# A change to a kernel

A Trainium2 kernel in raw Bass. Each change is traced through the code before it is run; then its result is given, and at the end why.

## The inputs

From the reference program:

~~~python
D_MODEL = 1024
BATCH = 1
SEQ = 128
DEPTH = 2
DEC_BATCH = 1
DEC_SEQ = 1024
PAST_LEN = 128
GRID_W = 64
N_MIXERS = 2
N_DIFF_LAYERS = (DEPTH + 1) // 2
N_GQA_LAYERS = DEPTH // 2
DIFF_HEADS = 8
DIFF_HEAD_DIM = 64
DIFF_WIDTH = DIFF_HEADS * 2 * DIFF_HEAD_DIM
GQA_HEADS = 16
GQA_KV_HEADS = 4
GQA_GROUP = GQA_HEADS // GQA_KV_HEADS
GQA_HEAD_DIM = 64
GQA_Q_WIDTH = GQA_HEADS * GQA_HEAD_DIM
GQA_KV_WIDTH = GQA_KV_HEADS * GQA_HEAD_DIM
ROPE_DIM = 64
ROPE_THETA = 10000.0
D_FF = 2816
CONV_WIDTH = 3
Q_BLOCK = 128
NORM_EPS = 1e-6
N_MOD = 6
kernel_name = "hybrid_diffattn_gqa_convffn_dit_step"
_drawn_inputs = setup_inputs
def setup_inputs(seed: int = 0) -> dict:
    key = jax.random.key(seed)
    ks = jax.random.split(key, 25)
    nrm = lambda k, shape: jax.random.normal(k, shape, jnp.float32)
    dh2 = 2 * DIFF_HEAD_DIM
    return {
        "x_prompt": nrm(ks[0], (BATCH, SEQ, D_MODEL)),
        "x_sample": nrm(ks[1], (DEC_BATCH, DEC_SEQ, D_MODEL)),
        "cache_k_diff": nrm(ks[2], (DEC_BATCH, N_DIFF_LAYERS, DIFF_HEADS, PAST_LEN, dh2)),
        "cache_v_diff": nrm(ks[3], (DEC_BATCH, N_DIFF_LAYERS, DIFF_HEADS, PAST_LEN, dh2)),
        "cache_k_gqa": nrm(ks[4], (DEC_BATCH, N_GQA_LAYERS, GQA_KV_HEADS, PAST_LEN, GQA_HEAD_DIM)),
        "cache_v_gqa": nrm(ks[5], (DEC_BATCH, N_GQA_LAYERS, GQA_KV_HEADS, PAST_LEN, GQA_HEAD_DIM)),
        "c": nrm(ks[6], (DEC_BATCH, D_MODEL)),
        "c_ctx": nrm(ks[7], (D_MODEL,)),
        "mod_w": nrm(ks[8], (DEPTH, D_MODEL, N_MOD * D_MODEL)) * D_MODEL ** -0.5,
        "mod_b": nrm(ks[9], (DEPTH, N_MOD * D_MODEL)) * 0.02,
        "norm_attn": 1.0 + 0.05 * nrm(ks[10], (DEPTH, D_MODEL)),
        "norm_ffn": 1.0 + 0.05 * nrm(ks[11], (DEPTH, D_MODEL)),
        "w_qkv_diff": nrm(ks[12], (N_DIFF_LAYERS, D_MODEL, 3 * DIFF_WIDTH)) * D_MODEL ** -0.5,
        "w_o_diff": nrm(ks[13], (N_DIFF_LAYERS, DIFF_WIDTH, D_MODEL)) * DIFF_WIDTH ** -0.5,
        "lambda_diff": 0.1 * nrm(ks[14], (N_DIFF_LAYERS, 4, DIFF_HEAD_DIM)),
        "subln_diff": 1.0 + 0.05 * nrm(ks[15], (N_DIFF_LAYERS, dh2)),
        "w_qkv_gqa": nrm(ks[16], (N_GQA_LAYERS, D_MODEL, GQA_Q_WIDTH + 2 * GQA_KV_WIDTH)) * D_MODEL ** -0.5,
        "w_o_gqa": nrm(ks[17], (N_GQA_LAYERS, GQA_Q_WIDTH, D_MODEL)) * GQA_Q_WIDTH ** -0.5,
        "q_norm_gqa": 1.0 + 0.05 * nrm(ks[18], (N_GQA_LAYERS, GQA_HEAD_DIM)),
        "k_norm_gqa": 1.0 + 0.05 * nrm(ks[19], (N_GQA_LAYERS, GQA_HEAD_DIM)),
        "w_up": nrm(ks[20], (DEPTH, D_MODEL, 2 * D_FF)) * D_MODEL ** -0.5,
        "conv_w": nrm(ks[21], (DEPTH, CONV_WIDTH, 2 * D_FF)) * CONV_WIDTH ** -0.5,
        "conv_b": nrm(ks[22], (DEPTH, 2 * D_FF)) * 0.02,
        "w_down": nrm(ks[23], (DEPTH, D_FF, D_MODEL)) * D_FF ** -0.5,
        "final_norm": 1.0 + 0.05 * nrm(ks[24], (D_MODEL,)),
    }
def setup_inputs(seed=0):
    import zlib
    import numpy as np
    out = dict(_drawn_inputs(seed))
    spreads = {}
    factors = {'cache_k_gqa': 5.487, 'cache_v_gqa': 5.064, 'q_norm_gqa': 8.0, 'conv_b': 3.801}
    for name, (base, spread) in spreads.items():
        noise = np.random.default_rng([zlib.crc32(name.encode()), seed]).standard_normal(out[name].shape)
        drawn = base * np.exp(spread * noise) if base else spread * noise
        out[name] = __import__('jax').numpy.asarray(drawn.astype(out[name].dtype))
    for name, factor in factors.items():
        out[name] = (out[name] * factor).astype(out[name].dtype)
    return out
~~~

## The kernel

This version passes the check below. Parts that the changes do not touch are left out, as marked.

~~~python
from collections import namedtuple
from contextlib import ExitStack
import numpy as np
import concourse.bass as bass
from concourse import mybir
F32 = mybir.dt.float32
F32R = mybir.dt.float32r
ALU = mybir.AluOpType
ACT = mybir.ActivationFunctionType
AX = mybir.AxisListType
P = 128
D = 1024
# ... lines 13 to 22 left out
HEADS = 8
# ... lines 24 to 26 left out
QT = NS // P
# ... lines 28 to 45 left out
class Ring:
# ... lines 47 to 49 left out
        self.before, self.per_head, self.head = before, per_head, head
        self.index = 0 if head is None else head
    def bank(self, name):
        return WORK + (self.before + self.names[name]) % 2
    def earlier(self, name):
        return self.index * (self.per_head // 2) + (self.before + self.names[name]) // 2
    def done(self, name):
        return self.index * self.per_head + self.before + self.names[name] + 1
# ... lines 58 to 61 left out
    def wait_read(self, eng, free, name):
        eng.wait_ge(*self.read(free, name))
    def read(self, free, name):
        return free[self.bank(name)], self.earlier(name) + 1
# ... lines 66 to 83 left out
def build(nc, a):
# ... lines 85 to 87 left out
    with ctx:
        sb = lambda n, s, d=F32: ctx.enter_context(nc.sbuf_tensor(n, s, d))
        g.PS = ctx.enter_context(nc.psum_tensor("psum", [P, 8, 512], F32))
        g.ident = sb("ident", [P, P])
# ... lines 92 to 95 left out
        g.par = sb("par", [P, 5 * P])
        g.mod = sb("mod", [P, 2 * NMOD, 2])
        g.sc = sb("sc", [P, KC, 32])
        g.coef = sb("coef", [P, 4, KC, 2])
# ... lines 100 to 105 stand in the diff
        g.wl = sb("wl", [P, 2, KC, P], F32R)
        g.one = sb("one", [P, 1])
        g.oh_save = nc.dram_tensor("oh_save", [HEADS, P, T], F32, kind="Internal").ap()
        g.ol_save = nc.dram_tensor("ol_save", [HEADS, P, T], F32, kind="Internal").ap()
# ... lines 110 to 124 left out
def scope(g, name, sbufs, sems, shared=None, reused=False):
    s = ExitStack()
    held = {n: s.enter_context(g.nc.sbuf_tensor(f"{name}_{n}", shape, dt)) for n, (shape, dt) in sbufs.items()}
    for n in sems.split():
        if reused:
            held[n] = g.nc.alloc_semaphore(name=f"{name}_{n}")
        elif shared is None:
# ... lines 132 to 136 left out
    if reused:
# ... lines 138 to 146 left out
        last = product(pe, g.PS[:, bank, 0:NB], wh[:, k, :], wl[:, k, :], g.Hh[:, k, n * NB:(n + 1) * NB],
                       g.Hl[:, k, n * NB:(n + 1) * NB], k == 0, k == KC - 1)
# ... lines 149 to 162 left out
def first_out_weights_hi(g, act, b, layer, m):
    act.wait_ge((b.wo_in0, b.wo_in1)[m], 16 * OUT_DMAS[layer])
    act.activation(g.wh[:, m, :, :], g.wr[:, m, :, :], ACT.Copy).then_inc(b.wo_hi, 1)
def first_out_weights_lo(g, pool, b, m):
    pool.wait_ge(b.wo_hi, m + 1)
    pool.tensor_tensor(g.wl[:, m, :, :], g.wr[:, m, :, :], g.wh[:, m, :, :].bitcast(F32), ALU.subtract).then_inc(b.wo_lo, 1)
OUT_LOADS = 16 * 2 * (HEADS - 1)
def load_outputs(g, sp, b):
    for k in range(HEADS - 1):
        sp.dma_start(g.Hh[:, k, :].bitcast(F32), g.oh_save[k]).then_inc(b.o_in, 16)
        sp.dma_start(g.Hl[:, k, :].bitcast(F32), g.ol_save[k]).then_inc(b.o_in, 16)
def store_output(g, pool, b, h, p, last, y, start):
    t0, n = PAIRS[p]
    pieces = 2 * (len(PAIRS) * h + p)
    cols = slice(t0 * P, (t0 + n) * P)
    y = y[:, 0:n * P]
    if last:
        hi, lo = g.Hh[:, HEADS - 1, cols], g.Hl[:, HEADS - 1, cols]
    else:
        hi, lo = b.yh[:, 0:n * P], b.yl[:, 0:n * P]
        pool.wait_ge(b.y_out, 16 * pieces + 16)
    pool.tensor_tensor(hi, y, g.one[:, :].to_broadcast([P, n * P]), ALU.mult).then_inc(b.y_split, 1)
    pool.wait_ge(b.y_split, pieces + start + 1)
    pool.tensor_tensor(lo, y, hi.bitcast(F32), ALU.subtract).then_inc(b.y_split, 1)
    if not last:
        pool.wait_ge(b.y_split, pieces + start + 2)
        for save, part in ((g.oh_save, hi), (g.ol_save, lo)):
            pool.dma_start(save[bass.ds(h, 1), :, cols].rearrange("o p t -> (o p) t"), part.bitcast(F32)).then_inc(b.y_out, 16)
# ... lines 191 to 203 left out
class Norm:
    def __init__(self, g, b, index, which, order, stat_banks, full=None):
        self.g, self.b, self.index, self.which, self.order = g, b, index, which, order
# ... lines 207 to 213 left out
        self.full = full
# ... lines 215 to 230 left out
        done = sums_before(self.order, e)
# ... lines 232 to 245 left out
    def root(self, pool, n):
        pool.wait_ge(self.b.ms_d, self.n0 + n + 1)
        pool.tensor_tensor(self.b.r[:, n, :], self.b.ms[:, n, :], self.g.half[:, 0:3], ALU.pow).then_inc(self.b.r_d, 1)
    def spread(self, pe, n):
        pe.wait_ge(self.b.r_d, self.n0 + n + 1)
        for i in range(3):
            last = pe.matmul(self.g.PS[:, self.banks[n], i * P:(i + 1) * P], self.b.r[:, n, i:i + 1].to_broadcast([P, P]),
                             self.g.ident[:, :], start=True, stop=True)
        last.then_inc(self.b.bc, 1)
# ... lines 255 to 291 left out
        last = dve.tensor_tensor(
            g.mod[:, 16 * s:16 * s + 16, cond].rearrange("p (j k) -> p j k", j=4),
            src.rearrange("p (k j c) -> p c j k", k=4, j=4)[:, cond],
            g.par[:, PC_MB + 16 * s:PC_MB + 16 * s + 16].rearrange("p (j k) -> p j k", j=4), ALU.add)
# ... lines 296 to 301 left out
        last = dve.scalar_tensor_tensor(g.coef[:, i, :, cond], g.mod[:, sc:sc + KC, cond], 1.0, g.par[:, w:w + KC], ALU.add, ALU.mult)
    return last
def phase_input(g):
    nc, a, PS = g.nc, g.a, g.PS
# ... lines 306 to 317 left out
    with stack, nc.Block() as block:
        @block.sync
        def _(sp):
# ... lines 321 to 339 left out
            sp.dma_start(b.lrow[:, :, :].rearrange("p a d -> p (a d)"),
                         a.lambda_diff.rearrange("l a d -> (l a d)").partition_broadcast(P)).then_inc(b.lam_in, 16)
# ... lines 342 to 377 left out
        def _(pool):
            pool.memset(b.rows[:, :, :], 0.0).then_inc(b.zeroed, 1)
            pool.memset(g.ident[:, :], 0.0).then_inc(b.const, 1)
# ... lines 381 to 451 left out
        def _(dve):
# ... lines 453 to 466 left out
            def guard(n):
                dve.wait_ge(b.x_sq, 3 * n + 3)
                dve.tensor_scalar(b.ms[:, n, :], b.ss[:, 3 * n:3 * n + 3], 1.0 / D, EPS, ALU.mult, ALU.add).then_inc(b.ms_d, 1)
# ... lines 470 to 488 left out
def phase_trunk(g, layer):
    nc, PS = g.nc, g.PS
# ... lines 491 to 510 left out
    with stack, nc.Block() as block:
# ... lines 512 to 758 left out
        def _(dve):
            def conv(i, j, step):
# ... lines 761 to 765 left out
                if step == 0:
                    dve.wait_ge(b.up_out, 4 * i + j + 1)
                    dve.tensor_scalar(c, u[:, 0:PADT], tap(0), bias, ALU.mult, ALU.add).then_inc(b.conv, 1)
                else:
                    dve.wait_ge(b.conv, n + step)
                    dve.scalar_tensor_tensor(c, u[:, step:step + PADT], tap(step), c, ALU.mult, ALU.add).then_inc(b.conv, 1)
            def mult(i, j):
                dve.wait_ge(b.conv, 3 * (4 * i + j) + 3)
                dve.wait_ge(b.silu, 2 * i + j // 2 + 1)
                dve.tensor_tensor(b.c[:, j, :], b.c[:, j - 1, :], b.c[:, j, :], ALU.mult).then_inc(b.prod, 1)
# ... lines 776 to 849 left out
def phase_final(g):
    nc, a, PS = g.nc, g.a, g.PS
# ... lines 852 to 854 left out
    y_out = [b.y_out0, b.y_out1]
    with stack, nc.Block() as block:
        @block.tensor
        def _(pe):
            for t in range(TT):
                if t >= 4:
                    pe.wait_ge(b.y_d, t - 3)
# ... lines 862 to 868 left out
        def _(act):
            act.dma_start(b.w[:, :], a.final_norm.partition_broadcast(P)).then_inc(b.w_in, 16)
# ... lines 871 to 876 left out
        def _(pool):
            for t in range(TT):
                pool.wait_ge(b.ms_d, t + 1)
                pool.tensor_tensor(b.r[:, t:t + 1], b.ms[:, t:t + 1], g.half[:, 0:1], ALU.pow).then_inc(b.r_d, 1)
        @block.vector
        def _(dve):
            dve.wait_ge(b.w_in, 16)
            def mean(t):
                dve.wait_ge(b.sq_d, t + 1)
                dve.tensor_scalar(b.ms[:, t:t + 1], b.ss[:, t:t + 1], 1.0 / D, EPS, ALU.mult, ALU.add).then_inc(b.ms_d, 1)
            mean(0)
            for t in range(TT):
                if t + 1 < TT:
                    mean(t + 1)
                dve.wait_ge(b.r_d, t + 1)
                if t >= 2:
                    dve.wait_ge(y_out[t % 2], 16 * (t // 2))
                dve.scalar_tensor_tensor(two(b.y[:, t % 2, :]), tile(t), b.r[:, t:t + 1], two(b.w[:, :]), ALU.mult,
                                         ALU.mult).then_inc(b.y_d, 1)
        @block.sync
        def _(sp):
            for t in range(TT):
                sp.wait_ge(b.y_d, t + 1)
                dst = a.y_sample[0, t * P:(t + 1) * P, :] if t < QT else a.y_prompt[0, :, :]
                sp.dma_start(dst, b.y[:, t % 2, :]).then_inc(y_out[t % 2], 16)
# ... lines 902 to 909 left out
def rotate_step(step, link, dve, x, lo_part, hi_part, off, width, cos, sin, rot=None):
# ... lines 911 to 914 left out
    elif step == 1:
        link(dve.tensor_tensor(rot, rot, sin[:, :], ALU.mult))
    elif step == 2:
        link(dve.tensor_tensor(x[:, s], x[:, s], rot, ALU.add))
    elif step == 3:
# ... lines 920 to 929 left out
TILES = QT + 1
STEPS = TILES + 1
def groups_of(t):
    return [(0, 3), (3, 3), (6, 3)] if t < QT else [(0, 1)]
PAIRS = [(0, 2), (2, 2), (4, 2), (6, 2), (8, 1)]
def transposes(g, pe, bank, row, c0, n):
    for c in range(n):
        last = pe.transpose(g.PS[:, bank, c * P:(c + 1) * P], row[:, (c0 + c) * P:(c0 + c + 1) * P], g.ident[:, :])
# ... lines 938 to 940 left out
def phase_diff_attention(g):
    nc, a, PS = g.nc, g.a, g.PS
    w = chunks(a.w_qkv_diff[0])
    b, stack = scope(g, "da", {
# ... lines 945 to 947 left out
        "rot": ([P, NS], F32), "mw": ([P, 2, 512], F32), "acc": ([P, 512], F32),
        "v": ([P, KW // P, P], F32), "e0": ([P, 2, NKEY], F32), "e1": ([P, NKEY], F32),
        "pt": ([P, TT, 2 * P], F32), "o": ([P, 2, 2 * P], F32), "sq": ([P, 2, 2 * P], F32), "y": ([P, 2, 2 * P], F32),
        "yh": ([P, 2 * P], F32R), "yl": ([P, 2 * P], F32R), "ck": ([P, P], F32),
# ... lines 952 to 963 stand in the diff
    def step_uses(h, s):
        ahead, ahead2 = h + 1 < HEADS, h + 2 < HEADS
        if s == 0:
# ... lines 967 to 973 stand in the diff
        u += [("PV", p) for p in PV_AT.get(s, [])]
# ... lines 975 to 981 stand in the diff
    USES = [[u for s in range(STEPS) for u in step_uses(h, s)] for h in range(HEADS)]
    BEFORE = [len(FIRST) + sum(len(u) for u in USES[:h]) for h in range(HEADS)]
    DONE_BEFORE_LAST = BEFORE[HEADS - 1]
    UNIT = {"k": 0, "q": 1, "v": 2}
    COL = {"q": 0, "k": HEADS, "v": 2 * HEADS}
    Head = namedtuple("Head", "index odd")
# ... lines 988 to 996 left out
    def after(h, n):
        return Head(h.index + n, (h.odd + n) % 2)
    HEAD0 = Head(0, 0)
# ... lines 1000 to 1003 left out
    with stack, nc.Block() as block:
        @block.sync
        def _(sp):
# ... lines 1007 to 1013 left out
            def cached_keys(h):
                if h.index:
                    sp.wait_ge(b.ko_out, 16 * h.index)
                sp.dma_start(b.ck[:, :], one(a.cache_k_diff, h)).then_inc(b.ck_in, 16)
            def new_keys(h, ring):
                ring.wait_read(sp, free, ("ko",))
                sp.dma_start(one(a.new_k_diff, h), b.ck[:, :]).then_inc(b.ko_out, 16)
            def swap_keys(h, ring):
                if h.index:
                    sp.wait_ge(b.rope, 2 * ROPE_STEPS * h.index)
                    ring.wait_read(sp, free, ("W", "k", 1))
                else:
                    sp.wait_ge(b.ahead, len(AHEAD))
                ring.wait_read(sp, free, ("W", "k", 2))
                rope_swap(sp, b.rot[:, :], b.k[:, PAST:NKEY], b.kswap)
            def swap_queries(h, ring):
                sp.wait_ge(b.rope, 2 * ROPE_STEPS * h.index + 3)
                if h.index:
# ... lines 1032 to 1037 stand in the diff
                sp.dma_start(b.cos[:, :], a.rope_cos).then_inc(b.tab, 16)
                swap_keys(HEAD0, ring)
                load_w(after(HEAD0, 1), "k")
                new_keys(HEAD0, ring)
                swap_queries(HEAD0, ring)
                load_w(after(HEAD0, 1), "q")
            def body(h, ring, ahead, ahead2):
                if not ahead:
                    sp.wait_ge(b.w_lo, 3 * HEADS - 2)
                    sp.wait_ge(b.full, DONE_BEFORE_LAST)
                    first_out_weights(g, sp, b, 0)
                if h.index:
                    sp.wait_ge(b.full, BEFORE[h.index - 1] + USES[h.index - 1].index(("PV", 4)) + 1)
                sp.wait_ge(b.v_out, 16 * h.index + 16)
                sp.dma_start(b.v[:, 0, :], one(a.cache_v_diff, h)).then_inc(b.cv_in, 16)
# ... lines 1053 to 1070 stand in the diff
            sp.wait_ge(b.v_out, 16 * HEADS + 16)
        @block.scalar
        def _(act):
            def w_hi(h, x):
                act.wait_ge(b.w_in, 16 * (unit(h, x) - 1))
                act.activation(g.wh[:, slot(h, x), :, :], g.wr[:, 0, :, :], ACT.Copy).then_inc(b.w_hi, 1)
            def copy_out(ring, use, dst, cols, parts=1, scale=1.0):
                act.wait_ge(b.full, ring.done(use))
                src = PS[:, ring.bank(use), 0:cols]
                act.activation(dst, src.rearrange("p (n t) -> p n t", n=parts) if parts > 1 else src, ACT.Copy, scale=scale)\
                    .then_inc(free[ring.bank(use)], 1)
            def project(ring, use, x, n):
                dst, off = {"k": (b.k, PAST), "q": (b.q, 0), "v": (b.vt, 0)}[x]
                dst, scale = dst[:, off + n * NB:off + (n + 1) * NB], SCALE if x == "q" else 1.0
                if ring is None:
                    act.activation(dst, PS[:, AHEAD[use], 0:NB], ACT.Copy, scale=scale).then_inc(b.ahead, 1)
                else:
                    copy_out(ring, use, dst, NB, scale=scale)
            def softmax(h, t):
                for m in range(2):
                    e = b.e0[:, t % 2, :] if m == 0 else b.e1[:, :]
                    act.wait_ge(b.nmax, 2 * (TILES * h.index + t) + m + 1)
                    act.activation(like_banks(e, t), banks(g, m, t), ACT.Exp, bias=b.nb[:, m:m + 1],
# ... lines 1094 to 1101 stand in the diff
            def others(ring, h, use):
                if use[0] == "PV":
                    outputs(ring, h, use[1])
                if use[0] == "W":
                    project(ring, use, *use[1:])
                if use[0] == "W+":
                    if h is None:
# ... lines 1109 to 1112 left out
                if use[0] == "ko":
                    if h is not None:
                        act.wait_ge(b.ko_out, 16 * h.index + 16)
                    copy_out(ring, use, b.ck[:, :], P)
            def next_slice(ring, h, s):
                if ("M", s - 1) in step_uses(h.index, s) and (h.index, s) != (SLICES - 1, STEPS - 2):
                    act.wait_ge(b.full, ring.done(("M", s - 1)))
                    load_slice(act, h.index + (s == STEPS - 2), s % KC)
            def first(ring):
# ... lines 1122 to 1124 left out
                for use in FIRST:
                    others(ring, None, use)
                    if use == ("W", "k", 2):
                        w_hi(HEAD0, "v")
                    if use == ("W", "q", 2):
                        w_hi(after(HEAD0, 1), "k")
                softmax(HEAD0, 0)
            def body(h, ring, ahead, ahead2):
                for s in range(STEPS):
                    uses = [u for u in step_uses(h.index, s) if u[0] not in ("M", "MT")]
                    first_w = [u for u in uses[:1] if u[0] == "W"]
                    if first_w and 0 < s < TILES:
                        next_slice(ring, h, s)
                        softmax(h, s)
                    for use in uses:
                        if use in first_w:
                            others(ring, h, use)
                        if use[0] == "vt":
                            if use[1] == 0:
                                act.wait_ge(b.v_out, 16 * h.index + 16)
# ... lines 1145 to 1149 left out
                    if not first_w and 0 < s < TILES:
                        next_slice(ring, h, s)
                        softmax(h, s)
                    for use in uses:
                        if use not in first_w and use[0] != "W+":
                            others(ring, h, use)
                    if ahead and s in (1, 4):
                        w_hi(after(h, 1), W_HI_AT[s])
                    if ahead2 and s == 7:
                        w_hi(after(h, 2), "k")
                    if not ahead and s in (2, 3):
# ... lines 1161 to 1163 left out
                if ahead:
                    softmax(after(h, 1), 0)
                if ahead2:
                    others(ring, h, ("W+",))
            heads(act, first, body)
        @block.gpsimd
        def _(pool):
            def w_lo(h, x):
                pool.wait_ge(b.w_hi, unit(h, x) - 1)
                pool.tensor_tensor(g.wl[:, slot(h, x), :, :], g.wr[:, 0, :, :], g.wh[:, slot(h, x), :, :].bitcast(F32),
                                   ALU.subtract).then_inc(b.w_lo, 1)
            def root(ring, p):
# ... lines 1176 to 1184 stand in the diff
                    pool.memset(b.y[:, 0, i:i + 1], 0.0).then_inc(b.y_split, 1)
                pool.dma_start(b.sin[:, :], a.rope_sin).then_inc(b.y_out, 16)
                w_lo(HEAD0, "v")
                w_lo(after(HEAD0, 1), "k")
            def body(h, ring, ahead, ahead2):
# ... lines 1190 to 1206 stand in the diff
            def project(ring, use, h, x, n):
                if n == 0:
                    pe.wait_ge(b.w_lo, unit(h, x) - 1)
                ring.wait_free(pe, free, use)
                linear_bank(g, pe, ring.bank(use), g.wh[:, slot(h, x)], g.wl[:, slot(h, x)], n).then_inc(b.full, 1)
            def do(ring, h, use):
                what, bank = use[0], ring.bank(use)
                if what == "W":
                    return project(ring, use, after(h, 1) if ring.head is not None else h, *use[1:])
                if what == "W+":
                    return project(ring, use, after(h, 2 if ring.head is not None else 1), "k", 0)
                if what == "M":
# ... lines 1219 to 1221 left out
                    for j in range(4):
                        last = pe.matmul(PS[32 * j:32 * j + 32, bank, :], g.sc[:, k, :], mw[j], start=True, stop=True)
                    last.then_inc(b.full, 1)
                    return
                if what == "MT":
                    ring.wait_read(pe, free, ("M", KC - 1))
                    ring.wait_free(pe, free, use)
                    for k in range(4):
                        last = pe.transpose(PS[:, bank, k * P:(k + 1) * P], b.acc[:, k * P:(k + 1) * P], g.ident[:, :])
# ... lines 1231 to 1233 left out
                out = PS[:, bank, :]
                if what == "vt":
                    for c in range(3):
                        t = 3 * use[1] + c
                        last = pe.transpose(out[:, c * P:(c + 1) * P], b.vt[:, t * P:(t + 1) * P], g.ident[:, :])
                elif what == "ck":
                    pe.wait_ge(b.ck_in, 16 * (h.index + 1) + 16 if ring.head is not None else 16)
                    last = pe.transpose(out[:, 0:P], b.ck[:, :], g.ident[:, :])
                elif what == "ko":
                    ring.wait_read(pe, free, ("W", "k", 2))
                    last = pe.transpose(out[:, 0:P], b.k[:, NKEY:KW], g.ident[:, :])
                elif what == "T":
                    t, (c0, n) = use[1], groups_of(use[1])[use[2]]
                    if use[2] == 0:
                        pe.wait_ge(b.prob, TILES * h.index + t + 1)
                    last = transposes(g, pe, bank, b.e0[:, t % 2, :], c0, n)
                elif what == "PV":
                    t0, n = PAIRS[use[1]]
                    if use[1] == 0:
                        pe.wait_ge(b.cv_in, 16 * h.index + 16)
                    evacuated = [("T", t, i) for t in range(t0, t0 + n) for i in range(len(groups_of(t)))]
                    evacuated = [u for u in evacuated if ring.bank(u) != bank]
# ... lines 1256 to 1259 left out
                        last = pe.matmul(out[:, 0:n * P], b.v[:, value_chunk(t0, c), :], b.pt[:, c, 0:n * P],
                                         start=c == 0, stop=c == nk - 1)
                elif what == "ST":
                    p = use[1]
# ... lines 1264 to 1275 stand in the diff
                if t == 0:
                    pe.wait_ge(b.rope, 2 * ROPE_STEPS * h.index + 2 * ROPE_STEPS)
                if h.index or t:
                    pe.wait_ge(b.exp, 2 * (TILES * h.index + t))
                for n, key, width in spans:
                    for x, (q, k) in enumerate(((b.nqh, b.nkh), (b.nql, b.nkh), (b.nqh, b.nkl))):
                        for m in range(2):
                            r = slice(m * DH, (m + 1) * DH)
                            done = pe.matmul(PS[:, 3 * m + n, 0:width], q[r, h.odd, t * P:(t + 1) * P], k[r, h.odd, key:key + width],
# ... lines 1285 to 1287 left out
            def first(ring):
                for use in FIRST:
                    do(ring, HEAD0, use)
                pe.wait_ge(b.ahead, len(AHEAD))
                scores_by_rows(HEAD0, 0)
            def body(h, ring, ahead, ahead2):
                for s in range(STEPS):
# ... lines 1295 to 1298 left out
                    if 0 < s < TILES:
                        scores_by_rows(h, s)
                    for use in uses:
                        if use[0] == "M":
                            continue
                        if ahead and use == ("PV", 4):
                            scores_by_rows(after(h, 1), 0)
# ... lines 1306 to 1308 left out
        def _(dve):
            def rope(h, x, steps):
                n = 2 * ROPE_STEPS * h.index + (ROPE_STEPS if x == "q" else 0) + steps[0]
                link = Chain(dve, b.rope, n)
                for step in steps:
                    if x == "k":
                        if step == 0:
                            dve.wait_ge(b.kswap, SWAP * h.index + SWAP)
                        rotate_step(step, link, dve, b.k, b.nkl[:, h.odd, :], b.nkh[:, h.odd, :], PAST, KW, b.cos, b.sin, b.rot[:, :])
                    else:
                        if step == 0:
                            dve.wait_ge(b.qswap, SWAP * h.index + SWAP)
                        rotate_step(step, link, dve, b.q, b.nql[:, h.odd, :], b.nqh[:, h.odd, :], 0, T, b.cos, b.sin, b.rot[:, :])
            dve.wait_ge(b.tab, 16)
            dve.wait_ge(b.y_out, 16)
            dve.tensor_scalar(b.wsub[:, :], g.par[:, PC_SUB:PC_SUB + 1], 1.0 - LAMBDA_INIT, None, ALU.mult).then_inc(b.sub, 1)
            dve.wait_ge(b.sub, 1)
            def maxima(h, t):
                for m in range(2):
                    dve.wait_ge(b.s_mm, 2 * (TILES * h.index + t) + m + 1)
                    dve.reduce_max(b.nb[:, m:m + 1], banks(g, m, t), AX.XY if t < QT else AX.X, negate=True).then_inc(b.nmax, 1)
            def combine(h, t):
                link = Chain(dve, b.soft, 3 * (TILES * h.index + t))
                e0, e1 = b.e0[:, t % 2, 0:keys(t)], b.e1[:, 0:keys(t)]
                dve.wait_ge(b.exp, 2 * (TILES * h.index + t) + 2)
                link(dve.reciprocal(b.rl[:, :], b.l[:, 1:2]))
                link(dve.scalar_tensor_tensor(b.c2[:, :], b.l[:, 0:1], b.rl[:, :], g.lam[:, 0:1], ALU.mult, ALU.mult))
                dve.scalar_tensor_tensor(e0, e1, b.c2[:, :], e0, ALU.mult, ALU.add).then_inc(b.prob, 1)
                link(dve.scalar_tensor_tensor(b.el[:, t:t + 1], b.l[:, 0:1], EPS, b.l[:, 0:1], ALU.mult, ALU.mult))
            def mean_square(ring, p):
                (t0, n), use = PAIRS[p], ("ST", p)
                dve.wait_ge(b.full, ring.done(use))
# ... lines 1341 to 1351 stand in the diff
                src = PS[:, ring.bank(use), :]
                if k == 0:
                    done = dve.tensor_copy(b.acc[:, :], src)
                else:
                    ring.wait_read(dve, free, ("M", k - 1))
                    done = dve.tensor_tensor(b.acc[:, :], b.acc[:, :], src, ALU.add)
                done.then_inc(free[ring.bank(use)], 1)
            def first(ring):
                ring.wait_read(dve, free, ("ck",))
                ring.wait_read(dve, free, ("ko",))
                rope(HEAD0, "k", range(ROPE_STEPS))
                rope(HEAD0, "q", range(ROPE_STEPS))
# ... lines 1364 to 1371 stand in the diff
                        maxima(h, s)
                    if ahead and s in K_ROPE:
                        if s == min(K_ROPE):
                            ring.wait_read(dve, free, ("ck",))
                            ring.wait_read(dve, free, ("ko",))
                        rope(after(h, 1), "k", K_ROPE[s])
                    if ahead and s in Q_ROPE:
                        rope(after(h, 1), "q", Q_ROPE[s])
                    combine(h, s)
                    for p in ST_AT.get(s, []):
                        mean_square(ring, p)
# ... lines 1383 to 1397 stand in the diff
    for m in range(2):
        last = pe.matmul(out[m * DH:(m + 1) * DH, :], r[:, m:m + 1].to_broadcast([P, DH]), g.ident[:, :], start=True, stop=True)
    return last
def load_gqa_weights(g, eng, x, slot, sem):
# ... lines 1402 to 1410 left out
def gqa_filler(j, s):
    if s in PAIR_AT:
        return [("PV", j, PAIR_AT[s])]
# ... lines 1414 to 1418 left out
def gqa_previous(j, s):
    return gqa_filler(j, s - 1) if s else (gqa_filler(j - 1, STEPS - 1) if j else [])
# ... lines 1421 to 1424 left out
def gqa_in_front(j, s):
    uses = gqa_transposes(j, s)
    if s == STEPS - 1:
# ... lines 1428 to 1437 left out
class Places:
    def __init__(self, uses):
        self.index, self.prior, self.place, count = {}, {}, {}, {}
        for i, (use, place) in enumerate(uses):
# ... lines 1442 to 1444 left out
    def done(self, use):
        return self.index[use] + 1
# ... lines 1447 to 1449 left out
    def wait_read(self, eng, free, use):
        eng.wait_ge(free[self.place[use]], self.prior[use] + 1)
    def number(self, use):
        return {"F": WORK, "C": WORK + 1}.get(self.place[use], self.place[use])
    def bank(self, g, use):
        return g.PS[:, self.number(use), :]
    def rows(self, g, use, n):
        return g.PS[:, self.number(use), 0:n * P].rearrange("p (c q) -> p c q", c=n)
def phase_gqa_attention(g):
    nc, a, PS = g.nc, g.a, g.PS
# ... lines 1460 to 1468 left out
    free = {"F": b.free0, "C": b.free1, 0: b.free2, 1: b.free3, 2: b.free4}
# ... lines 1470 to 1484 left out
    ring = Places([(u, "FC"[i % 2]) for i, u in enumerate(FIRST)]
                  + [(u, gqa_place(u)) for j in range(HEADS) for s in range(STEPS) for u in gqa_transposes(j, s) + gqa_filler(j, s)])
# ... lines 1487 to 1495 left out
    with stack, nc.Block() as block:
        @block.sync
        def _(sp):
# ... lines 1499 to 1508 left out
            def swap_queries(j):
                if j == 0:
                    sp.wait_ge(b.ahead, len(AHEAD))
# ... lines 1512 to 1527 left out
            for p in range(2):
                for m in range(2):
                    sp.dma_start(ck[:, p, m * DH:(m + 1) * DH], a.cache_k_gqa[0, 0, 2 * p + m]).then_inc(b.ck_in, 16)
            sp.dma_start(b.cos[:, :], a.rope_cos).then_inc(b.tab, 16)
            swap_keys(0)
            for p in range(2):
                for m in range(2):
                    sp.dma_start(b.v[:, p, 0, m * DH:(m + 1) * DH], a.cache_v_gqa[0, 0, 2 * p + m]).then_inc(b.cv_in, 16)
# ... lines 1536 to 1552 left out
            sp.wait_ge(b.y_out, 32 * len(PAIRS) * (HEADS - 1) + 16)
            load_outputs(g, sp, b)
            sp.wait_ge(b.o_in, OUT_LOADS)
# ... lines 1556 to 1558 left out
        def _(act):
# ... lines 1560 to 1599 left out
            def softmax(j, t):
                for m in range(2):
# ... lines 1602 to 1605 left out
                    act.wait_ge(b.nmax, 2 * (TILES * j + t) + m + 1)
                    act.activation(like_banks(b.e[:, m, :], t), banks(g, m, t), ACT.Exp, bias=b.nb[:, m:m + 1],
                                   scale=b.r[:, j % 2, t, m:m + 1], accum_out=b.l[:, t % 4, m:m + 1]).then_inc(b.exp, 1)
            def filler_out(use):
                if use[0] == "Q":
                    queries_out(*use[1:])
                if use[0] == "PV":
# ... lines 1613 to 1615 left out
                    if done:
                        act.wait_ge(b.y_d, done)
# ... lines 1618 to 1670 left out
        def _(pool):
# ... lines 1672 to 1676 left out
            def root(x):
# ... lines 1678 to 1682 left out
                pool.tensor_tensor(r.rearrange("p a b -> p (a b)"), b.ms[:, :, :].rearrange("p a b -> p (a b)"),
                                   g.half[:, 0:1].to_broadcast([P, 2 * TT]), ALU.pow).then_inc(b.r_d, 1)
            def store(j, p):
                done = len(PAIRS) * j + p
                pool.wait_ge(b.y_d, done + 1)
                store_output(g, pool, b, j, p, j == HEADS - 1, b.y[:, done % 2, :], 0)
            pool.dma_start(b.sin[:, :], a.rope_sin).then_inc(b.y_out, 16)
# ... lines 1690 to 1708 left out
            pool.wait_ge(b.y_split, 2 * len(PAIRS) * HEADS)
        @block.tensor
        def _(pe):
# ... lines 1712 to 1722 left out
            def key_roots(p):
                pe.wait_ge(b.r_d, MEAN["K", p])
# ... lines 1725 to 1729 left out
            def prompt_keys(p):
                pe.wait_ge(b.normed, 3 * p + 3)
                pe.wait_ge(*((b.ck_d, 2), (b.ko_d, 1))[p])
                pe.transpose(PS[:, 4, (2 + p) * P:(3 + p) * P], k[p][:, NKEY:KW], g.ident[:, :]).then_inc(b.side, 1)
# ... lines 1734 to 1741 left out
            def scores(j, t):
# ... lines 1743 to 1748 left out
                if j or t:
                    pe.wait_ge(b.exp, 2 * (TILES * j + t))
# ... lines 1751 to 1760 left out
            def tile_transposes(use):
                _, j, t, m, i = use
                if i == 0:
                    pe.wait_ge(b.exp, 2 * (TILES * j + t) + m + 1)
# ... lines 1765 to 1770 left out
            def weighted_values(j, p):
# ... lines 1772 to 1774 left out
                pe.wait_ge(b.rl_d, len(PAIRS) * j + p + 1)
                for i in range(n):
                    broadcast_heads(g, pe, out[:, BC0 + i * P:BC0 + (i + 1) * P], b.rl[:, i, :])
                if p == 0 and j % 4 == 0:
                    pe.wait_ge(b.cv_in, 16 * 4)
# ... lines 1780 to 1790 left out
            pe.wait_ge(b.ahead, 3)
            pe.wait_ge(b.ck_in, 16 * 4)
# ... lines 1793 to 1795 left out
            pe.wait_ge(b.ahead, len(AHEAD))
# ... lines 1797 to 1822 left out
            for j in range(HEADS):
                for s in range(STEPS):
# ... lines 1825 to 1833 left out
                    for use in gqa_filler(j, s):
                        if use[0] == "Q":
                            project(use[:2], use[2])
                        elif use[0] == "QS":
                            ring.wait_free(pe, free, use)
                            mean_squares(ring.bank(g, use)[:, 0:2 * TT], b.sq, 3 * NN + NN * use[1]).then_inc(b.full, 1)
# ... lines 1840 to 1842 left out
        def _(dve):
            def guard(x, src):
                c = MEAN[x]
                if c > 1:
                    dve.wait_ge(b.r_d, c - 1)
# ... lines 1848 to 1861 left out
            def normal_keys(p):
                dve.wait_ge(b.side, SIDE[f"KB{p}"])
                for n in range(NN):
                    s = slice(PAST + n * NB, PAST + (n + 1) * NB)
                    dve.scalar_tensor_tensor(k[p][:, s], k[p][:, s], g.par[:, PC_KN:PC_KN + 1], PS[:, 1 + n, 0:NB], ALU.mult,
                                             ALU.mult).then_inc(b.normed, 1)
            def maxima(j, t):
                for m in range(2):
# ... lines 1870 to 1872 left out
                    if t == 0 and m == 0:
                        dve.wait_ge(b.r_d, MEAN["Q", j])
                    dve.wait_ge(b.mx, c)
                    dve.tensor_tensor(b.nb[:, m:m + 1], b.nm[:, m:m + 1], b.r[:, j % 2, t, m:m + 1], ALU.mult).then_inc(b.nmax, 1)
            def sums(j, p):
                t0, n = PAIRS[p]
                dve.wait_ge(b.exp, 2 * (TILES * j + t0 + n))
                dve.reciprocal(b.rl[:, 0:n, :], b.l[:, t0 % 4:t0 % 4 + n, :]).then_inc(b.rl_d, 1)
            def divide(j, p):
                n, done = PAIRS[p][1] * P, len(PAIRS) * j + p
                ring.wait_read(dve, free, ("PV", j, p))
                if done >= 2:
                    dve.wait_ge(b.y_split, 2 * (done - 1))
                dve.tensor_tensor(b.y[:, done % 2, 0:n], b.yb[:, 0, 0:n], b.yb[:, 1, 0:n], ALU.mult).then_inc(b.y_d, 1)
            dve.tensor_scalar(b.wq[:, :], g.par[:, PC_QN:PC_QN + 1], SCALE, None, ALU.mult).then_inc(b.wq_d, 1)
            dve.wait_ge(b.tab, 16)
            dve.wait_ge(b.y_out, 16)
# ... lines 1890 to 1900 left out
            for j in range(HEADS):
                for s in range(STEPS):
# ... lines 1903 to 1910 left out
                    for use in gqa_previous(j, s):
                        if use[0] == "QS":
                            dve.wait_ge(b.full, ring.done(use))
                            guard(("Q", use[1]), ring.bank(g, use)[:, 0:2 * TT]).then_inc(free[ring.place[use]], 1)
# ... lines 1915 to 1945 left out
~~~

## The check

Each version is built for the chip and then run in the instruction-level simulator with its race detector on. The run must end, and the outputs must be finite and agree with the reference within bounds. A version can fail by a data race, a semaphore race, a deadlock, NaN or inf, wrong values, a read of memory that it has not written, or a refusal by the build. The simulator fills memory that was never written with NaN and refuses most reads of bytes that still belong to an earlier tile.

## Change 1, to the kernel above

~~~diff
--- before.py
+++ after.py
@@ -100,6 +100,7 @@
         g.lam = sb("lam", [P, 4])
         g.Hh = sb("Hh", [P, KC, T], F32R)
         g.Hl = sb("Hl", [P, KC, T], F32R)
+        g.r_rows = nc.dram_tensor("r_rows", [2, 2, P], F32, kind="Internal").ap()
         g.x_save = nc.dram_tensor("x_save", [P, KC, T], F32, kind="Internal").ap()
         g.wr = sb("wr", [P, 2, KC, P])
         g.wh = sb("wh", [P, 2, KC, P], F32R)
@@ -952,12 +953,12 @@
         "nb": ([P, 2], F32), "l": ([P, 2], F32), "rl": ([P, 1], F32), "c2": ([P, 1], F32), "el": ([P, TT], F32),
         "ms": ([P, 5, 2], F32), "r": ([P, 5, 2], F32), "wsub": ([P, 1], F32)},
         "tab w_in w_hi w_lo free0 free1 ahead mw_in coef full s_mm nmax exp prob rope kswap qswap"
-        " ck_in cv_in ko_out v_out r_d y_out sub soft y_split wo_in0 wo_in1 wo_hi wo_lo o_in", reused=True)
+        " ck_in cv_in ko_out v_out r_d r_out r_in y_d y_out sub soft y_split wo_in0 wo_in1 wo_hi wo_lo o_in", reused=True)
     free = {WORK: b.free0, WORK + 1: b.free1}
     SLICES = 5
     mw = [b.mw[:, 0, :], b.mw[:, 1, :]] + [g.wr[:, 1, 4 * j:4 * j + 4, :].rearrange("p k n -> p (k n)") for j in range(2)]
     PROJ = [None, ("k", 1), ("k", 2), ("q", 0), ("q", 1), ("q", 2), ("v", 0), ("v", 1), ("v", 2)]
-    PV_AT, ST_AT, BC_AT = {2: [0], 4: [1], 6: [2], 8: [3], 9: [4]}, {3: [0], 5: [1], 7: [2], 9: [3, 4]}, {4: [0], 6: [1], 8: [2], 9: [3, 4]}
+    PV_AT, ST_AT, Y_AT = {2: [0], 4: [1], 6: [2], 8: [3], 9: [4]}, {3: [0], 5: [1], 7: [2], 9: [3, 4]}, {5: [0], 7: [1], 9: [2]}
     K_ROPE, Q_ROPE = {4: (0, 1), 5: (2, 3), 6: (4,)}, {7: (0, 1, 2), 8: (3, 4)}
     W_HI_AT = {1: "q", 4: "v", 7: "k"}
     Y0 = 3
@@ -967,7 +968,7 @@
             return [("vt", i) for i in range(3)]
         tiles = [("T", s - 1, i) for i in range(len(groups_of(s - 1)))]
         if s == STEPS - 1:
-            last = tiles + [("PV", 4), ("ST", 3), ("ST", 4)] + [("W+",)] * ahead2 + [("BC", 3), ("BC", 4)]
+            last = tiles + [("PV", 4), ("ST", 3), ("ST", 4)] + [("W+",)] * ahead2
             return [("MT",)] * (h < SLICES) + last
         proj = [("W",) + PROJ[s]] if ahead else []
         u = proj + tiles if s == STEPS - 2 else tiles + proj
@@ -975,7 +976,6 @@
         u += [("ST", p) for p in ST_AT.get(s, [])]
         if ahead and s in (2, 3):
             u += [("ck",) if s == 2 else ("ko",)]
-        u += [("BC", p) for p in BC_AT.get(s, [])]
         return [("M", s - 1)] * (h < SLICES) + u
     AHEAD = {("W", "k", 0): 0, ("W", "q", 0): 2, ("W", "k", 1): 1, ("W", "q", 1): 3}
     FIRST = [("W", "k", 2), ("ck",), ("ko",), ("W", "q", 2), ("W", "v", 0), ("W", "v", 1), ("W", "v", 2), ("W+",)]
@@ -1032,6 +1032,27 @@
                     ring.wait_read(sp, free, ("W", "q", 1))
                 ring.wait_read(sp, free, ("W", "q", 2))
                 rope_swap(sp, b.rot[:, :], b.q[:, 0:NS], b.qswap)
+            def spread_out(h, p):
+                n, done = PAIRS[p][1], len(PAIRS) * h.index + p
+                sp.wait_ge(b.r_d, done + 1)
+                if done >= 2:
+                    sp.wait_ge(b.r_in, 16 * (done - 1))
+                sp.dma_start(g.r_rows[done % 2].rearrange("i q -> q i"), b.r[:, p, :],
+                             allow_slow_non_contiguous=True).then_inc(b.r_out, 16)
+            def spread_in(h, p):
+                n, done = PAIRS[p][1], len(PAIRS) * h.index + p
+                sp.wait_ge(b.r_out, 16 * done + 16)
+                sp.wait_ge(b.y_split, max(2 * (done - 1), 0) + Y0)
+                sp.dma_start(b.y[:, done % 2, 0:n * P],
+                             g.r_rows[done % 2, 0:n].rearrange("i q -> (i q)").partition_broadcast(P)).then_inc(b.r_in, 16)
+            def spread(h, p):
+                spread_out(h, p)
+                spread_in(h, p)
+            def spread_end(h):
+                spread_out(h, 3)
+                spread_out(h, 4)
+                spread_in(h, 3)
+                spread_in(h, 4)
             def first(ring):
                 load_w(HEAD0, "v")
                 cached_keys(HEAD0)
@@ -1053,18 +1074,25 @@
                 ring.wait_read(sp, free, ("vt", 2))
                 sp.dma_start(one(a.new_v_diff, h), b.v[:, KW // P - 1, :]).then_inc(b.v_out, 16)
                 if not ahead:
+                    for p in range(3):
+                        spread(h, p)
                     sp.wait_ge(b.y_out, 32 * len(PAIRS) * (HEADS - 1) + 16)
                     load_outputs(g, sp, b)
+                    spread_end(h)
                     return
                 load_w(after(h, 1), "v")
                 cached_keys(after(h, 1))
                 swap_keys(after(h, 1), ring)
+                spread(h, 0)
                 if ahead2:
                     load_w(after(h, 2), "k")
                 new_keys(after(h, 1), ring)
+                spread(h, 1)
                 swap_queries(after(h, 1), ring)
+                spread(h, 2)
                 if ahead2:
                     load_w(after(h, 2), "q")
+                spread_end(h)
             heads(sp, first, body)
             sp.wait_ge(b.o_in, OUT_LOADS)
             sp.wait_ge(b.ko_out, 16 * HEADS)
@@ -1094,8 +1122,8 @@
                                    accum_out=b.l[:, m:m + 1]).then_inc(b.exp, 1)
             def outputs(ring, h, p):
                 n = PAIRS[p][1] * P
-                if p >= 2:
-                    ring.wait_read(act, free, ("BC", p - 2))
+                if h.index or p >= 2:
+                    act.wait_ge(b.y_d, len(PAIRS) * h.index + p - (1 if p else 0))
                 act.wait_ge(b.full, ring.done(("PV", p)))
                 act.activation(b.sq[:, p % 2, 0:n], PS[:, ring.bank(("PV", p)), 0:n], ACT.Square)
                 copy_out(ring, ("PV", p), b.o[:, p % 2, 0:n], n)
@@ -1176,9 +1204,9 @@
                 n = PAIRS[p][1]
                 ring.wait_read(pool, free, ("ST", p))
                 pool.tensor_tensor(b.r[:, p, 0:n], b.ms[:, p, 0:n], g.half[:, 0:n], ALU.pow).then_inc(b.r_d, 1)
-            def store(ring, h, p, last):
-                ring.wait_read(pool, free, ("BC", p))
-                store_output(g, pool, b, h.index, p, last, b.y[:, (h.odd + p) % 2, :], Y0)
+            def store(h, p):
+                pool.wait_ge(b.y_d, len(PAIRS) * h.index + p + 1)
+                store_output(g, pool, b, h.index, p, h.index == HEADS - 1, b.y[:, (h.odd + p) % 2, :], Y0)
             def first(ring):
                 pool.memset(b.v[:, KW // P - 1, :], 0.0).then_inc(b.v_out, 16)
                 for i in range(Y0):
@@ -1190,17 +1218,20 @@
                 for s in range(STEPS):
                     for p in ST_AT.get(s, []):
                         root(ring, p)
-                    for p in BC_AT.get(s - 1, []):
-                        store(ring, h, p, not ahead)
+                    for p in Y_AT.get(s, []):
+                        store(h, p)
+                    if s == 1 and h.index:
+                        for p in (3, 4):
+                            store(after(h, -1), p)
                     if ahead and s in (1, 4):
                         w_lo(after(h, 1), W_HI_AT[s])
                     if ahead2 and s == 7:
                         w_lo(after(h, 2), "k")
                     if not ahead and s in (2, 3):
                         first_out_weights_lo(g, pool, b, s - 2)
-                for p in BC_AT[STEPS - 1]:
-                    store(ring, h, p, not ahead)
             heads(pool, first, body)
+            for p in (3, 4):
+                store(after(HEAD0, HEADS - 1), p)
             pool.wait_ge(b.y_split, 2 * len(PAIRS) * HEADS + Y0)
         @block.tensor
         def _(pe):
@@ -1264,12 +1295,6 @@
                     ring.wait_read(pe, free, ("PV", p))
                     for i in range(PAIRS[p][1]):
                         last = pe.matmul(out[:, i:i + 1], b.sq[:, p % 2, i * P:(i + 1) * P], g.ones_v[:, :], start=True, stop=True)
-                elif what == "BC":
-                    p = use[1]
-                    pe.wait_ge(b.r_d, len(PAIRS) * h.index + p + 1)
-                    for i in range(PAIRS[p][1]):
-                        last = pe.matmul(out[:, i * P:(i + 1) * P], b.r[:, p, i:i + 1].to_broadcast([P, P]), g.ident[:, :],
-                                         start=True, stop=True)
                 last.then_inc(b.full, 1)
             def scores_by_rows(h, t):
                 spans = [(n, n * NB, NB) for n in range(NN)] if t < QT else [(0, NKEY, P)]
@@ -1341,11 +1366,12 @@
                 dve.tensor_tensor(b.ms[:, p, 0:n], b.el[:, t0:t0 + n], PS[:, ring.bank(use), 0:n], ALU.add)\
                     .then_inc(free[ring.bank(use)], 1)
             def normalise(ring, h, p):
-                n, use = PAIRS[p][1] * P, ("BC", p)
-                dve.wait_ge(b.full, ring.done(use))
-                dve.wait_ge(b.y_split, 2 * (len(PAIRS) * h.index + p) + Y0 - 2)
-                dve.scalar_tensor_tensor(b.y[:, (h.odd + p) % 2, 0:n], b.o[:, p % 2, 0:n], b.wsub[:, :], PS[:, ring.bank(use), 0:n],
-                                         ALU.mult, ALU.mult).then_inc(free[ring.bank(use)], 1)
+                n, done = PAIRS[p][1] * P, len(PAIRS) * h.index + p
+                if ring is not None:
+                    ring.wait_read(dve, free, ("PV", p))
+                dve.wait_ge(b.r_in, 16 * done + 16)
+                y = b.y[:, done % 2, 0:n]
+                dve.scalar_tensor_tensor(y, b.o[:, p % 2, 0:n], b.wsub[:, :], y, ALU.mult, ALU.mult).then_inc(b.y_d, 1)
             def accumulate(ring, h, k):
                 use = ("M", k)
                 dve.wait_ge(b.full, ring.done(use))
@@ -1364,8 +1390,11 @@
                 maxima(HEAD0, 0)
             def body(h, ring, ahead, ahead2):
                 for s in range(TILES):
-                    for p in BC_AT.get(s - 1, []):
+                    for p in Y_AT.get(s, []):
                         normalise(ring, h, p)
+                    if s == 1 and h.index:
+                        for p in (3, 4):
+                            normalise(None, after(h, -1), p)
                     if ("M", s - 1) in step_uses(h.index, s):
                         accumulate(ring, h, s - 1)
                     if s:
@@ -1383,15 +1412,15 @@
                 if h.index < SLICES:
                     dve.wait_ge(b.full, ring.done(("MT",)))
                     add_mod_bias(g, dve, h.index + 1, PS[:, ring.bank(("MT",)), :]).then_inc(free[ring.bank(("MT",))], 1)
-                for p in BC_AT[TILES - 1]:
+                for p in Y_AT[TILES]:
                     normalise(ring, h, p)
                 for p in ST_AT[TILES]:
                     mean_square(ring, p)
                 if ahead:
                     maxima(after(h, 1), 0)
-                for p in BC_AT[TILES]:
-                    normalise(ring, h, p)
             heads(dve, first, body)
+            for p in (3, 4):
+                normalise(None, after(HEAD0, HEADS - 1), p)
             for i in range(1, 4):
                 coefficients(g, dve, i)
 def broadcast_heads(g, pe, out, r):
~~~

### Trace

1. Hunks in order.
 - `build`: new DRAM `g.r_rows` [2,2,128] F32.
 - Semaphores `r_out r_in y_d` are added.
 - `BC_AT` is replaced by `Y_AT = {5:[0],7:[1],9:[2]}`. `("BC",p)` leaves `step_uses` (both places), which renumbers ring banks 6 and 7 (if WORK is 6).
 - SP: `spread_out`, `spread_in`, `spread`, `spread_end`, placed in `body`.
 - ACT: `outputs` waits on `y_d`.
 - Pool: `store` waits on `y_d`, and pairs 3 and 4 move to step 1 of the next head.
 - PE: the BC matmuls are removed.
 - DVE: `normalise` reads `b.y` in place and waits on `r_in`; pairs 3 and 4 move to the next head.

2. Ring. `ring.bank` and `ring.done` derive from the same `step_uses` list on every engine, and BEFORE is summed from it. The removed users of BC were the PE producer, `normalise`'s free increment, ACT's `wait_read` and Pool's `wait_read`; all four are changed. `step_uses(h.index, s)` compares Python integers, so heads are traced separately. The `heads` helper is left out. No stale BC name remains in the printed code.

3. Data layout. `r_rows[done % 2].rearrange("i q -> q i")` takes [128,2] from `b.r[:, p, :]`. `spread_in` reads `[done % 2, 0:n]` as (i q) and broadcasts it to 128 partitions, giving y[:, i*128+q] = r[q,i]. The removed matmul against the identity gave the same. Scaling by `b.o` and `wsub` is unchanged.

4. Buffer y. Its slot is done%2 = (5h+p)%2 = (h+p)%2, matching Pool's `(h.odd + p) % 2`. Each store adds 2 to `y_split` after Y0 = 3, so store done-2 finishes at 3+2(done-1). `spread_in` waits for exactly that; for done = 0 and 1 it waits for 3, the memsets. This closes for done = 0, 1, 8 and 39.

5. Buffers o and sq.
 - h=0, p=2: ACT waits `y_d` 1, so pair 0 is normalised.
 - h=0, p=4: it waits 3, pair 2.
 - h=1, p=0 waits 5 and p=1 waits 5, so pairs 3 and 4 of head 0 are done.
 - `normalise` needs `r_in`, which descends from `r_d` and so from ST, hence PE has also finished `b.sq`. `y_d` has one producer, the in-order DVE. Closed.

6. Deadlock.
 - Steady head: `swap_keys(h+1)` needs W k 2 (step 2) and precedes `spread(h,0)`, which needs ST 0 (step 3). DVE wants `kswap` at step 4 and `r_in` at step 5.
 - `spread(h,1)` needs ST 1 (step 5), then `swap_queries`, wanted at step 7 after `normalise(1)`.
 - `spread(h,2)` needs ST 2 (step 7), wanted at step 9.
 - ACT's `outputs(4)` needs `normalise(2)`. DVE runs that before `mean_square` 3 and 4.
 - Pool at step 9 runs `root(3)` and `root(4)`, then `store(2)`, so `spread_in(4)` can obtain `y_split`.
 - Pairs 3 and 4 then wait on DVE at step 1 of the next head, and SP has issued them before entering that body.
 - Head 7: `y_out` 32*35+16 includes stores (6,3) and (6,4), issued by Pool at step 1 of head 7. No cycle appears.

7. Are semaphores `r_out` and `r_in` exact for pairs 0 to 2? For h=0, `spread_out(1)` requires `mean_square(1)`, which DVE issues after `normalise(0)` at step 5; that normalise waited `r_in` 16. So in(0) has landed before out(1) is issued. Likewise `normalise(1)` (step 7) precedes `mean_square(2)`, and `normalise(2)` precedes `mean_square` 3 and 4. At any moment one DMA per semaphore is in flight. Closed for these.

8. `spread_end` differs. For h=0:
 - out(3): waits `r_d` 4 and `r_in` 32; DMA; `r_out` aims at 64.
 - out(4): waits `r_d` 5 and `r_in` 48; DMA; `r_out` aims at 80.
 - in(3): waits `r_out` 16*3+16 = 64.
 Is out(3) complete before out(4) is issued? The `r_in` 48 wait concerns in(0..2). `r_d` 5 comes from Pool's root, which does not depend on out(3). Nothing orders them, so both DMAs can be in flight on `r_out` with value 48.
 A 64 can be reached from, say, 9 increments of out(3) and 7 of out(4). The Trainium skill's DMA page states this case: with two DMAs in flight sharing one semaphore, a wait meant for the first can pass through the second's early engine completions, and completion is not FIFO per issuing engine. in(3) may then read `r_rows[1]` before out(3) has landed.

9. The same on `r_in`: in(3) is issued, then in(4) after `r_out` 80 and `y_split` 2*(4-1)+3 = 9, that is store 2. Neither requires in(3) to land. `normalise(None, h0, 3)` waits `r_in` 16*3+16 = 64, while in(3) and in(4) together can carry it from 48 to 80. DVE may read y slot 1 with part of the rows missing. For `normalise` of pair 4, 80 is the full total and is safe. The pattern repeats in all eight heads, head 7 included.

10. Would the passing code show the same sharing without trouble? `store_output` puts two DMAs on `y_out`, but its wait `16 * pieces + 16` is the total of everything issued, the sin load included. `load_outputs` is waited for as a total, OUT_LOADS. `phase_final` keeps `y_out0` and `y_out1` apart for two stores in flight. None of these waits for the earlier of two, as steps 8 and 9 do.

11. Operand of out(4). `root(4)` writes `b.r[:, 4, 0:1]`, since PAIRS[4] has n=1, while `spread_out` sends `b.r[:, p, :]`, both columns; its `n` is unused. No printed line writes `b.r[:, 4, 1]`. The stray values land in `r_rows[done%2, 1]`, and in(4) reads only `0:1`, so no result uses them. Whether those bytes held data from the earlier phase depends on allocation that is not printed. This is a second possible fault, of kind G or E, if the DMA source itself is checked.

12. `b.r` reuse: `root` of pair p in the next head follows `mean_square`, which follows that pair's `normalise`, whose `r_in` follows `r_out`. This holds apart from the ambiguity above. Engine legality: the DMAs touch only SBUF and DRAM, the element-wise transposed write carries its allow flag, and `normalise` no longer touches PSUM. Space: SBUF gains nothing.

13. Weighing. The intermediate waits on `r_out` (64) and `r_in` (64) can each be met by increments of two different DMAs, from the first head on, and no line orders them. The unwritten column of `b.r` ranks second, since its value goes nowhere and its earlier contents are not shown. The forecast is a semaphore race in `spread_end`.

Verdict before the run: it fails with a semaphore race (chance of passing: 8 in 100).

### Result

The version read memory that it had not written, or went out of bounds.

~~~text
RuntimeError: Attempt to read data for sbuf tensor da_r (id: 64) accessed memory that's partially uninitialized
~~~

## Trying a fix

Step 11: tensor `da_r` is `b.r`, and `spread_out` of pair 4 reads the column `root` never writes. The transfer must stop at column `n`. Steps 8 and 9 remain: serialising pairs 3 and 4 by landed `r_in` also makes both 64 waits exact.

~~~diff
--- before.py
+++ after.py
@@ -1036,7 +1036,7 @@
                 n, done = PAIRS[p][1], len(PAIRS) * h.index + p
                 sp.wait_ge(b.r_d, done + 1)
-                if done >= 2:
-                    sp.wait_ge(b.r_in, 16 * (done - 1))
-                sp.dma_start(g.r_rows[done % 2].rearrange("i q -> q i"), b.r[:, p, :],
+                if done:
+                    sp.wait_ge(b.r_in, 16 * done)
+                sp.dma_start(g.r_rows[done % 2, 0:n].rearrange("i q -> q i"), b.r[:, p, 0:n],
                              allow_slow_non_contiguous=True).then_inc(b.r_out, 16)
             def spread_in(h, p):
@@ -1050,8 +1050,6 @@
                 spread_in(h, p)
             def spread_end(h):
-                spread_out(h, 3)
-                spread_out(h, 4)
-                spread_in(h, 3)
-                spread_in(h, 4)
+                spread(h, 3)
+                spread(h, 4)
             def first(ring):
                 load_w(HEAD0, "v")
~~~

Pair 4 now sends and reads back only the column that `root` wrote. Each `spread_out` follows the landing of every earlier `spread_in`, so the waits on `r_out` and `r_in` count one DMA at a time. The new wait depends on a transfer already issued, so it adds no cycle. The remaining risk is a later fault in heads 1 to 7, hidden because the run stopped first, perhaps in the renumbered ring or left-out lines. Chance of passing: 82 in 100.

The patched version passed the check.

The run confirms that sending columns `0:n` removes the refused read. That slice cures it; the order change was not run alone, so it does not prove that steps 8 and 9 would have been reported, and the patched version was not run on a chip. By reading, it closes both overlaps. It gives up overlapping pairs 3 and 4; one `r_out` and one `r_in` per slot would keep that.

## Why change 1 failed

The rule comes from the check's text: a version can fail by a read of memory that it has not written. The result shows that a DMA source counts even where its value is unused. Before the change the PE loop over `range(PAIRS[p][1])` took one column for the last pair. For this fault only the checker objects: no `spread_in` reads the stray value, and in heads 0 to 6 a later two-column pair rewrites its row of `r_rows` before that row is read.

The trace in hindsight. Step 13 went wrong. Step 11 had the exact fault, and step 13 then ranked it second because "its value goes nowhere and its earlier contents are not shown", assuming the checker might excuse an unused read or count older bytes. The stated check does not ask whether the value is used. The order in `spread_end` also weighed against the forecast: `spread_out(h, 4)` is issued before `spread_in(h, 3)`, so the DMA with the unwritten source is issued ahead of the `r_out` wait for 64 that step 8 blamed.

The overlaps of steps 8 and 9 were not run to a report, so the forecast race is neither confirmed nor refuted as something this check would name. The reading of the code behind them holds: the second DMA's increments were ordered neither after the wait for 64 nor after the increments it counts. By the Trainium skill's DMA page, that sharing can let such a wait pass early on a chip. In the patched version out(4) waits for `r_in` to show in(3) landed, so in(4) comes after it too, and both waits count one DMA at a time.

To carry over. When a read that stopped at column `n` becomes a read of the whole row, by a DMA or by an engine, compare its source with what the producer writes for the shortest case. Under a written-bytes check, an unwritten column that a DMA source covers is already a failure, even where its value is unused.
